# A change to a kernel

A Trainium2 kernel in Tile. Each change is traced through the code before it is run; then its result is given, and at the end why.

## The inputs

From the reference program:

~~~python
D_MODEL = 1024
BATCH = 1
SEQ = 512
DEPTH = 2
N_META = 16
CHUNK = 64
EPS = 1e-6
HG_HEADS = 4
HG_DIM = 128
HG_WIDTH = HG_HEADS * HG_DIM
RET_HEADS = 4
RET_DK = 32
RET_DV = 64
RET_QK_WIDTH = RET_HEADS * RET_DK
RET_V_WIDTH = RET_HEADS * RET_DV
ROPE_BASE = 10000.0
LRU_WIDTH = 256
LRU_BLOCKS = 4
LRU_BLOCK = LRU_WIDTH // LRU_BLOCKS
LRU_CONV = 4
LRU_C = 8.0
D_MIX = HG_WIDTH + RET_V_WIDTH + LRU_WIDTH
IN_SIZES = (HG_WIDTH, HG_WIDTH, HG_WIDTH, HG_WIDTH,
            RET_QK_WIDTH, RET_QK_WIDTH, RET_V_WIDTH, RET_V_WIDTH,
            LRU_WIDTH, LRU_WIDTH)
IN_COLS = sum(IN_SIZES)
IN_SPLITS = tuple(int(s) for s in np.cumsum(IN_SIZES)[:-1])
D_FF = 2816
FFN_CONV = 3
N_MIXERS = 2
N_ATTN_LAYERS = (DEPTH + 1) // 2
N_GMLP_LAYERS = DEPTH // 2
DIFF_HEADS = 8
DIFF_HEAD_DIM = D_MODEL // DIFF_HEADS // 2
DIFF_V_DIM = 2 * DIFF_HEAD_DIM
DIFF_QK_WIDTH = DIFF_HEADS * 2 * DIFF_HEAD_DIM
DIFF_V_WIDTH = DIFF_HEADS * DIFF_V_DIM
Q_BLOCK = 128
GMLP_GROUPS = 8
def setup_inputs(seed=0):
    out = dict(first_inputs(seed))
    for name, value in second_inputs(seed + 1).items():
        if name != "x":
            out[name + "_2"] = value
    return out
def setup_inputs(seed=0):
    import zlib
    import numpy as np
    out = dict(_drawn_inputs(seed))
    spreads = {}
    factors = {'lru_gate_a_b': 6.231, 'lru_gate_i_b': 4.59}
    for name, (base, spread) in spreads.items():
        noise = np.random.default_rng([zlib.crc32(name.encode()), seed]).standard_normal(out[name].shape)
        drawn = base * np.exp(spread * noise) if base else spread * noise
        out[name] = __import__('jax').numpy.asarray(drawn.astype(out[name].dtype))
    for name, factor in factors.items():
        out[name] = (out[name] * factor).astype(out[name].dtype)
    return out
~~~

## The kernel

This version passes the check below. Parts that the changes do not touch are left out, as marked.

~~~python
import math
from contextlib import ExitStack, contextmanager
import numpy as np
import concourse.bass as bass
import concourse.tile as tile
from concourse import mybir
F32 = mybir.dt.float32
F32R = mybir.dt.float32r
AF = mybir.ActivationFunctionType
ALU = mybir.AluOpType
AX = mybir.AxisListType
PSUM = bass.MemoryType.PSUM
P = 128
D = 1024
KD = D // P
# ... lines 16 to 24 left out
PGROUPS = ((0, 2), (2, 4), (4, 7), (7, 11))
# ... lines 26 to 40 left out
W1_ORDER = _w1_order()
AOUT_ORDER = (4, 5, 6, 7, 0, 1, 2, 3)
_COLS = {}
def _layout_cols():
    n = 0
    for name, c in (
        [(f"{a}{l}", KD) for l in range(2) for a in ("norm_mix_g", "norm_ffn_g", "ffn1_norm", "mix_norm", "ffn2_norm")]
        + [("final_norm_g", KD)]
# ... lines 49 to 52 left out
        + [("q_norm", 1), ("k_norm", 1), ("subln", 1), ("lamq1", 1), ("lamk1", 1), ("lamq2", 1), ("lamk2", 1),
           ("gmlp_b_in", 16), ("gmlp_b_out", KD), ("ln_g", 16), ("ln_b", 16)]
# ... lines 55 to 58 left out
NCOLS = _layout_cols()
# ... lines 60 to 63 left out
class WStream:
# ... lines 65 to 72 left out
        self.items, self.parts = [], []
        self.slot_of, self.taken = {}, set()
        self.half_of, self.held = {}, {}
# ... lines 76 to 79 left out
    def item(self, ap, stage=None):
        self.items.append([ap, stage, 0])
        return len(self.items) - 1
    def part(self, key, src, n, a=0, sums=(), wide=False):
        for o, x, y in sums:
            for t in (o, x, y):
                self.items[t][2] += 1
        self.items[src][2] += 2
        self.parts.append((key, src, a, n, sums, wide))
    def add(self, key, ap, stage=None, wide=False):
        n = ap.shape[1]
        t = self.item(ap, stage)
        for a in range(0, n, n if wide else self.HALF):
            self.part(key, t, n if wide else min(n - a, self.HALF), a, (), wide)
# ... lines 94 to 99 left out
    def add_pair(self, key, quad, stage):
        st = {}
        def get(n, i):
            if n not in st:
                st[n] = self.item([quad[j] for j in i] if isinstance(i, tuple) else quad[i], stage)
            return st[n]
        def step(n):
            k = key + (n,)
            if n == 0:
                self.part(k, get("11", 0), 1024, 0, (), True)
            elif n == 1:
                self.part(k, get("s", (1, 2)), 1024, 0, (), True)
            elif n == 2:
                self.part(k, st["11"], 1024, 0, ((st["11"], st["11"], st["s"]),), True)
            elif n == 3:
                self.part(k, get("12", 3), 1024, 0, (), True)
            elif n == 4:
                self.part(k, get("21", (1, 0)), 1024, 0, (), True)
            elif n == 5:
                self.part(k, st["12"], 1024, 0, ((st["12"], st["12"], st["11"]),), True)
            else:
                self.part(k, get("22", 2), 1024, 0, (), True)
# ... lines 122 to 128 left out
    def close_stage(self):
        assert all(s < self.RAW for s in self.taken) and all(h < 2 * self.SPLIT for h in self.held)
        del self.raws[self.RAW:], self.his[self.SPLIT:], self.los[self.SPLIT:]
        self.stage = None
    def _oldest(self, free):
        return min(free, key=lambda x: self.used_at.get(x, -1))
    def _load(self, upto=None):
        while self.n_load < min(len(self.items), upto or len(self.items)):
            ap, stage, _ = self.items[self.n_load]
            own = stage is not None and stage == self.stage
# ... lines 139 to 142 left out
            s = min(extra or free, key=lambda x: self.used_at.get(("r", x), -1))
            self.taken.add(s)
            self.slot_of[self.n_load] = s
            if isinstance(ap, list):
# ... lines 147 to 165 left out
    def _hi(self):
        if self.n_hi >= len(self.parts):
            return False
        key, src, a, n, sums, wide = self.parts[self.n_hi]
        if any(t not in self.slot_of for t in [src] + [t for o in sums for t in o]):
            self._load()
            if any(t not in self.slot_of for t in [src] + [t for o in sums for t in o]):
                return False
        w = 1024 if wide else self.HALF
        own = self.stage is not None and self.items[src][1] == self.stage
# ... lines 176 to 182 left out
        hs = min(free, key=lambda f: max(self.used_at.get(("h", h), -1) for h in f))
# ... lines 184 to 191 left out
        hi = self.his[hs[0] // 2][:, c:c + n]
        self.nc.scalar.activation(out=hi, in_=self._tile(src)[:, a:a + n], func=AF.Copy)
        self._drop(src)
# ... lines 195 to 197 left out
    def _lo(self):
        key, src, a, n, sums, wide = self.parts[self.n_lo]
        hs = self.half_of[self.n_lo]
        c = (hs[0] % 2) * self.HALF
        hi, lo = self.his[hs[0] // 2][:, c:c + n], self.los[hs[0] // 2][:, c:c + n]
        self.nc.vector.tensor_tensor(lo, self._tile(src)[:, a:a + n], hi.bitcast(F32), ALU.subtract)
        self._drop(src)
# ... lines 205 to 214 left out
    def prime(self, n=None):
        self._load(n)
    def prepare(self):
        self._ahead()
    def get(self, key):
        assert self.parts[self.i][0] == key, (key, self.parts[self.i][0])
        while self.i < len(self.parts) and self.parts[self.i][0] == key:
            self._ahead()
            while self.n_lo <= self.i:
                assert self.n_hi > self.n_lo, (key, self.parts[self.n_hi][0], self.taken)
                self._lo()
            i = self.i
            n, hs = self.parts[i][3], self.half_of.pop(i)
            c = (hs[0] % 2) * self.HALF
            self.i += 1
            yield self.his[hs[0] // 2][:, c:c + n], self.los[hs[0] // 2][:, c:c + n], n // P
            for h in hs:
                del self.held[h]
                self.age += 1
                self.used_at["h", h] = self.age
class Model:
    def __init__(self, tc, io):
        assert set(self.MERGE) == set(range(KD))
        self.tc, self.nc, self.io = tc, tc.nc, io
        self.pending_norm = None
        self.later = []
        self.rest = []
        self.n_s = 4
        self.slabwise = False
        self.budget = 0.0
        self.table, self.table_load, self.table_users = None, None, []
    def col(self, name, j=0):
        c, n = _COLS[name]
# ... lines 248 to 261 stand in the diff
            mybir.DependencyInfo(mybir.DependencyClass.NoSync, mybir.DependencyReason.DATA), reason="activation tables")
    def act(self, out, a, f, **k):
        want = TABLES.get(f)
        if want is not None and want != self.table:
            load = self.nc.scalar.preload_act_table_set(want)
            for i in self.table_users:
                self.after(load, i)
            self.table, self.table_load, self.table_users = want, load, []
        i = self.nc.scalar.activation(out=out, in_=a, func=f, **k)
        if want is not None:
            self.after(i, self.table_load)
            self.table_users.append(i)
    def mm(self, out, lhsT, rhs, start=True, stop=True, **k):
# ... lines 275 to 281 stand in the diff
    def unit(self, key, x, new=None, ps=None, first=True, final=True):
        if ps is None:
            ps = new() if new else self.new_g()
        parts = self.parts(ps)
        k, last = 0, self.ws.slabs(key) - 1
        for hi, lo, n in self.ws.get(key):
            for j in range(n):
                wh, wl = hi[:, j * P:(j + 1) * P], lo[:, j * P:(j + 1) * P]
                xh, xl = x(k)
                for ww, xx, a, b in (
                        (wh, xh, first and k == 0, False), (wh, xl, False, False), (wl, xh, False, final and k == last)):
                    for o, c in parts:
                        self.mm(o, ww, xx[:, c], start=a, stop=b)
                k += 1
                if self.slabwise:
                    self.advance(self.budget)
            if self.budget and k <= last and not self.slabwise:
                self.advance(self.budget)
        if self.pending_norm is not None:
            f, self.pending_norm = self.pending_norm, None
            f()
# ... lines 303 to 308 stand in the diff
            return t[:, 0, :] if self.T == T2 else t
        return self.psum.tile([P, 512], F32, tag="g", name="g", bufs=4)
    def new_g2(self):
        return self.new_s(), self.new_s()
    def new_s(self):
        return self.psum.tile([P, 512], F32, tag="s", name="s", bufs=self.n_s)
    def hv(self, k):
        return self.h[k][:, T1 - self.T:T1]
    def parts(self, ps):
        if self.T == T2:
            return [(ps, slice(0, T2))]
        n = self.T // 2
        a, b = ps if isinstance(ps, tuple) else (ps[:, 0, :], ps[:, 1, :])
        return [(a[:, 0:n], slice(0, n)), (b[:, 0:n], slice(n, 2 * n))]
# ... lines 323 to 333 left out
    STEPS = ((0, "a", True), (1, "c", True), (4, "a", False), (2, "b", True), (5, "a", False), (3, "c", False),
# ... lines 335 to 337 left out
    def slot(self, k, s, lo=False):
        n = self.T // 2
        if s < 4:
            t = (self.xlo if lo else self.xhi)[2 * k + s // 2]
            c = s % 2
        else:
            t = self.tx[k][{(4, 0): 0, (5, 0): 0, (4, 1): 2, (5, 1): 2, (6, 0): 1, (6, 1): 1}[s, int(lo)]]
            c = int(lo) if s == 6 else s - 4
        return t[:, c * n:(c + 1) * n]
    def slots(self, k, s, lo=False):
        n = self.T // 2
        t = (self.xlo if lo else self.xhi)[2 * k + s // 2] if s < 4 else self.tx[k][2 * int(lo)]
        return t[:, 0:2 * n]
    def prep_first(self, k, g, ng):
        n = self.T // 2
        a, b = self.hv(k)[:, 0:n], self.hv(k)[:, n:2 * n]
# ... lines 354 to 357 left out
        self.tt(d, a, b, ALU.subtract)
        self.act(self.slot(k, 0), a, AF.Copy, scale=ng)
        self.act(self.slot(k, 1), d, AF.Copy, scale=g)
        self.stt(self.slot(k, 0, True), a, ng, self.slot(k, 0).bitcast(F32), ALU.mult, ALU.subtract)
        self.stt(self.slot(k, 1, True), d, g, self.slot(k, 1).bitcast(F32), ALU.mult, ALU.subtract)
    def prep_second(self, k, g1, g2):
        n = self.T // 2
        h1, h2, t4 = self.hv(k), self.hv(k + 4), self.shared(12, name="t4")[:, 0:n]
        b2, t = (self.np.tile([P, T1], F32, tag=t, name="ops", bufs=1)[:, 0:2 * n] for t in ("nx", "nw"))
        self.act(b2, h2, AF.Copy, scale=g2)
        self.stt(t[:, n:2 * n], h1[:, n:2 * n], g1, b2[:, n:2 * n], ALU.mult, ALU.subtract)
        self.stt(t[:, 0:n], h1[:, 0:n], g1, t[:, n:2 * n], ALU.mult, ALU.subtract)
        self.act(self.slots(k, 4), t, AF.Copy)
        self.tt(t4, b2[:, 0:n], t[:, 0:n], ALU.subtract)
        self.tt(self.slots(k, 4, True), t, self.slots(k, 4).bitcast(F32), ALU.subtract)
        self.act(self.slot(k, 6), t4, AF.Copy)
        self.act(self.slots(k, 2), h2, AF.Copy, scale=g2)
        self.tt(self.slot(k, 6, True), t4, self.slot(k, 6).bitcast(F32), ALU.subtract)
    def prep_third(self, k, g2):
        self.stt(self.slots(k, 2, True), self.hv(k + 4), g2, self.slots(k, 2).bitcast(F32), ALU.mult, ALU.subtract)
    def prep_pair(self, m, gname, late=False):
        g = lambda j: self.col(gname, j)
        rest = []
        if m < 4:
            self.prep_first(m, g(m), self.ncols[:, _COLS[gname][0] + m:_COLS[gname][0] + m + 1])
        else:
            self.prep_second(m - 4, g(m - 4), g(m))
            rest.append(lambda: self.prep_third(m - 4, g(m)))
        rest.append(lambda: self.prep_sq(m))
# ... lines 387 to 391 left out
    def pair_step(self, key, n, ps):
        s, _, start = self.STEPS[n]
        w = self.T // 2
        for wh, wl, _ in self.ws.get(key + (n,)):
            for e in range(2):
                o = ps[:, e, 0:w]
                for k in range(4):
                    c = slice((4 * e + k) * P, (4 * e + k + 1) * P)
                    xh, xl = self.slot(k, s), self.slot(k, s, True)
                    self.mm(o, wh[:, c], xh, start and k == 0, False, skip_group_check=not start)
                    self.mm(o, wh[:, c], xl, False, False, skip_group_check=not start)
                    self.mm(o, wl[:, c], xh, False, k == 3, skip_group_check=not start)
# ... lines 404 to 407 left out
        if n == 4 and self.pending_norm is not None:
            f, self.pending_norm = self.pending_norm, None
            f()
        elif self.later:
            self.later.pop(0)()
    def xg(self, k):
        return self.xhi[k], self.xlo[k]
    def prep(self, k, gname):
        self.prep_x(k, gname)
# ... lines 417 to 423 stand in the diff
        if k == 0:
            self.act(self.ssq[:, 0:T], self.hv(k), AF.Square)
        else:
            self.act(sq[:, 0:T], self.hv(k), AF.Square)
            self.tt(self.ssq[:, 0:T], self.ssq[:, 0:T], sq[:, 0:T], ALU.add)
    def finish_norm(self):
        parts = self.parts(self.new_s() if self.T == T2 else (self.new_s(), self.new_s()))
        self.means(parts, self.ones_d, self.ssq[:, 0:self.T])
        self.rsqrt_parts(self.rstd, parts)
    def means(self, parts, ones, src):
        n = src.shape[1]
        hi, lo = (self.np.tile([P, T1], F32R, tag=t, name="nsplit", bufs=1)[:, 0:n] for t in ("nw", "nx"))
        self.split(src, hi, lo)
        for o, c in parts:
            self.mm(o, ones, hi[:, c], True, False)
            self.mm(o, ones, lo[:, c], False, True)
    def rsqrt_parts(self, out, parts):
        n = max(c.stop for _, c in parts)
# ... lines 442 to 444 left out
            self.act(x[:, c], o, AF.Identity, scale=-0.5, bias=self.halfeps)
            self.act(out[:, c], o, AF.Ln, bias=self.eps)
        self.act(out[:, 0:n], out[:, 0:n], AF.Exp, scale=-0.5)
        self.act(w[:, 0:n], out[:, 0:n], AF.Square)
        self.tt(w[:, 0:n], w[:, 0:n], x[:, 0:n], ALU.mult)
        self.stt(out[:, 0:n], w[:, 0:n], 1.5, out[:, 0:n], ALU.add, ALU.mult)
    def units(self):
# ... lines 452 to 458 stand in the diff
            self.pair_units((0, l, 0), io["w1_up"][l], io["w1_down"][l])
        for l in range(DEPTH):
            self.pair_units((1, l, 1), io["w2a_up"][l], io["w2a_down"][l])
            if l == 0:
                for g in range(2):
                    for n, kind in enumerate("qkv"):
                        for kp in range(4):
                            ws.add((1, l, kind, g, kp), io["wa_in"][2 * n + g, kp])
                for half, order in enumerate((AOUT_ORDER, range(KD))):
                    for n in range(4):
                        t = ws.item(io["wa_out"][half, n])
                        for i in range(2):
                            ws.part((1, l, "aout", order[2 * n + i], half), t, 512, 512 * i)
            else:
                for n in range(4):
                    for kp in range(4):
                        ws.add((1, l, "gv", n, kp), io["wg_v"][n, kp])
                for half in range(2):
                    for j in range(8):
                        ws.add((1, l, "gu", half * 8 + j), io["wg_u"][half * 8 + j])
                    for m in range(KD):
                        ws.add((1, l, "gout", half, m), io["wg_out"][m, half])
            self.pair_units((1, l, 2), io["w2b_up"][l], io["w2b_down"][l])
    def pair_seq(self):
        seq = []
        for gi, (a, b) in enumerate(PGROUPS):
            for p in range(a, b):
                late = list(range(KD)) if gi and p == a else []
                for n in range(7):
                    seq.append(("step", p, n))
                    if n > 1 and late:
                        seq.append(("down", gi - 1, late.pop(0)))
                seq += [("down", gi - 1, m) for m in late]
        return seq + [("down", len(PGROUPS) - 1, m) for m in range(KD)]
    def pair_units(self, key, up, down):
        step = {}
        for what, n, m in self.pair_seq():
            if what == "step":
                if m == 0:
                    step[n] = self.ws.add_pair(key + ("pair", n), up[n], key)
                step[n](m)
            else:
                a, b = PGROUPS[n]
                self.ws.add(key + ("down", n, m), down[m][:, 2 * a * P:2 * b * P], key, wide=True)
    def run(self):
        tc, nc, io = self.tc, self.nc, self.io
        with ExitStack() as ctx:
            cp = ctx.enter_context(tc.tile_pool(name="const", bufs=1))
            hp = ctx.enter_context(tc.tile_pool(name="h", bufs=1))
            wp = ctx.enter_context(tc.tile_pool(name="w", bufs=1))
            self.np = ctx.enter_context(tc.tile_pool(name="norm", bufs=1))
            self.h = [hp.tile([P, T1], F32, name=f"h{k}") for k in range(KD)]
            self.xhi = [hp.tile([P, T1], F32R, name=f"xhi{k}") for k in range(KD)]
            self.xlo = [hp.tile([P, T1], F32R, name=f"xlo{k}") for k in range(KD)]
# ... lines 513 to 515 left out
            self.cols = cp.tile([P, NCOLS], F32, name="cols")
# ... lines 517 to 520 left out
            self.one_d = cp.tile([P, 1], F32, name="one_d")
            self.ident = cp.tile([P, P], F32, name="ident")
            self.perm = cp.tile([P, P], F32, name="perm")
            self.tri = cp.tile([P, P], F32, name="tri")
            self.neg = cp.tile([P, P], F32, name="neg")
            self.ws = WStream(nc, wp)
            self.units()
            self.T, self.block = T1, 1
# ... lines 529 to 540 stand in the diff
            nc.vector.memset(self.lneps, LNEPS)
            nc.gpsimd.memset(self.one_d, 1.0 / D)
            self.block1()
            self.T, self.block = T2, 2
            self.block2()
    def block1(self):
# ... lines 547 to 553 stand in the diff
            v = self.np.tile([P, T1], F32, tag="nx", name="nx", bufs=1)[:, 0:P]
            if n < 2:
                self.nc.vector.memset(v, 1.0 / (D, P)[n])
            else:
                self.nc.gpsimd.dma_start(v, self.io["sq"][4])
            self.act(t, v, AF.Copy)
        self.pending_norm = self.finish_norm
        for l in range(DEPTH):
            with tc.tile_pool(name="psm1", bufs=1, space=PSUM, reuse_waits="tile") as self.psum:
                self.mixer1(l)
            self.ffn1(l)
    def ffn1(self, l):
        tc, nc = self.tc, self.nc
        key = (0, l, 0)
        nextg = f"norm_mix_g{l + 1}" if l + 1 < DEPTH else None
# ... lines 569 to 572 left out
        with self.ffn_pools() as fp:
# ... lines 574 to 579 left out
            self.ws.open_stage(key, fp, 4, 2)
            chain = {c: self.psum.tile([P, 2, 512], F32, name="chain" + c) for c in "acb"}
            ahead = {}
            first, second, both = slice(pad, pad + w), slice(pad + w, pad + n_in), slice(pad, pad + n_in)
            r = self.rstd
            def conv(p, f):
                y = []
                for e, kind in enumerate(("gate", "val")):
                    t, j = u[:, e, f, :], e * KF + 2 * p + f
                    y.append(fp.tile([P, T1], F32, tag="y" + kind, name="y", bufs=1 + e)[:, 0:n_out])
                    self.act(y[e], t[:, lead:lead + n_out], AF.Identity, scale=self.col(cw, 2 * 44 + j), bias=self.col(f"ffn_conv_b{l}", j))
                    self.stt(y[e], t[:, lead - 1:lead - 1 + n_out], self.col(cw, 44 + j), y[e], ALU.mult, ALU.add)
                    self.stt(y[e], t[:, lead - 2:lead - 2 + n_out], self.col(cw, j), y[e], ALU.mult, ALU.add)
# ... lines 593 to 596 left out
            for what, n, m in self.pair_seq():
                if what == "step":
# ... lines 599 to 603 left out
                    elif m == 3:
                        self.tt(u[:, :, 0, first], b, ev[0], ALU.subtract)
                    elif m == 4:
                        self.tt(u[:, :, 1, second], a, ev[1], ALU.subtract)
                    elif m == 5:
                        self.tt(u[:, :, 0, second], c, ev[2], ALU.subtract)
                        self.tt(u[:, :, 0, both], u[:, :, 0, both], self.each(r[:, 0:n_in]), ALU.mult)
                        conv(n, 0)
                    else:
                        self.tt(u[:, :, 1, second], u[:, :, 1, second], self.each(r[:, w:n_in]), ALU.mult)
                        self.tt(u[:, :, 1, first], a, self.each(r[:, 0:w]), ALU.mult)
                        conv(n, 1)
                        chain["a"], chain["b"] = chain["b"], chain["a"]
                else:
                    self.T = n_out
                    hm = self.hv(m)
# ... lines 620 to 628 left out
            self.ws.close_stage()
        self.n_s = 4
        self.pending_norm = self.finish_norm if nextg else self.finish_both
    @contextmanager
    def ffn_pools(self):
        with self.tc.tile_pool(name="psf", bufs=1, space=PSUM, reuse_waits="tile") as self.psum, \
                self.tc.tile_pool(name="ffn", bufs=1, reuse_waits="tile") as fp:
# ... lines 636 to 639 left out
    def down_unit(self, key, n, m, ghi, glo):
        for hi, lo, slabs in self.ws.get(key + ("down", n, m)):
            for c in self.token_parts():
                ps = self.new_s()[:, 0:c.stop - c.start]
                self.down_slabs(ps, c, n, hi, lo, 0, slabs, slabs, ghi, glo)
                yield ps, c
    def token_parts(self):
        T = self.T
        return [slice(0, T)] if T == T2 else [slice(0, T // 2), slice(T // 2, T)]
    def down_slabs(self, ps, c, n, hi, lo, a, b, slabs, ghi, glo):
        for k in range(a, b):
            wh, wl = hi[:, k * P:(k + 1) * P], lo[:, k * P:(k + 1) * P]
            xh, xl = (g[(PGROUPS[n][0] + k // 2) % 4][:, k % 2, c] for g in (ghi, glo))
            self.mm(ps, wh, xh, k == 0, False)
            self.mm(ps, wh, xl, False, False)
            self.mm(ps, wl, xh, False, k == slabs - 1)
    def down_ahead(self, key, n, places, ghi, glo):
        units = {}
        for m, place in enumerate(places):
            get = self.ws.get(key + ("down", n, m))
            hi, lo, slabs = next(get)
            parts = []
            for i, c in enumerate(self.token_parts()):
                ps = (self.new_s() if place is None else place[:, i, :])[:, 0:c.stop - c.start]
                self.down_slabs(ps, c, n, hi, lo, 0, slabs - 2, slabs, ghi, glo)
                parts.append((ps, c))
            units[m] = get, hi, lo, slabs, parts
        def rest(get, hi, lo, slabs, parts):
            for ps, c in parts:
                self.down_slabs(ps, c, n, hi, lo, slabs - 2, slabs, slabs, ghi, glo)
                yield ps, c
            assert next(get, None) is None
        return {m: rest(*u) for m, u in units.items()}
    def prep_both(self, m):
        hm, gf = self.hv(m), self.col("final_norm_g", m)
# ... lines 675 to 681 stand in the diff
        if m < 4:
            self.prep_first(m, g(m), self.ngains[:, m:m + 1])
        else:
            self.prep_second(m - 4, g(m - 4), g(m))
            self.prep_third(m - 4, g(m))
        for s, scale in ((self.ssq[:, 0:T2], 1.0), (self.ssq2, gf)):
            if m == 0:
                self.act(s, hm, AF.Square, scale=scale)
            else:
                sq = self.np.tile([P, T1], F32, tag="sq", name="sq", bufs=1)[:, 0:T2]
                self.act(sq, hm, AF.Square, scale=scale)
                self.tt(s, s, sq, ALU.add)
    def finish_both(self):
        r, t = self.rstd[:, 0:T2], self.ssq2
        r1 = self.np.tile([P, T1], F32, tag="sq", name="rstd1", bufs=1)[:, 0:T2]
        ps, ps2 = self.new_s(), self.new_s()
# ... lines 698 to 704 left out
        def stream(k):
            hm = self.hv(k)
            self.later.append(lambda: self.stt(hm, hm, self.col("final_norm_g", k), r1, ALU.mult, ALU.mult))
        for k in range(KD):
# ... lines 709 to 716 left out
    def ffn2(self, l, which, nextg):
# ... lines 718 to 720 left out
        with self.ffn_pools() as fp:
# ... lines 722 to 725 left out
            self.ws.open_stage(key, fp, 4, 2)
            chain = {c: self.psum.tile([P, 2, 512], F32, name="chain" + c) for c in "acb"}
            r = self.rstd[:, 0:T2]
            for what, n, m in self.pair_seq():
                if what == "step":
# ... lines 731 to 735 left out
                    elif m == 3:
                        self.tt(y[:, :, 0, 0:w], b, ev[0], ALU.subtract)
                    elif m == 4:
                        self.tt(y[:, :, 1, w:], a, ev[1], ALU.subtract)
                    elif m == 5:
                        self.tt(y[:, :, 0, w:], c, ev[2], ALU.subtract)
# ... lines 742 to 751 left out
                else:
                    hm = self.hv(m)
                    for ps, _ in self.down_unit(key, n, m, ghi, glo):
                        self.stt(hm, ps, 0.5, hm, ALU.mult, ALU.add)
                    if n == len(PGROUPS) - 1:
                        if nextg is None:
                            nc.sync.dma_start(self.io["out"][m], hm)
# ... lines 759 to 762 left out
            self.ws.close_stage()
        self.n_s = 4
        if nextg:
            self.pending_norm = self.finish_norm
    def start(self, gen, name):
        self.streams.append([gen, next(gen, None), name])
    def step(self, s):
        s[1] = next(s[0], None)
        if s[1] is None:
# ... lines 772 to 774 left out
    def advance(self, budget):
        for s in list(self.streams):
            first = True
            while s[1] is not None and self.ready(s):
                kind, cost = s[1][:2]
                if (kind == "T" and not first) or (budget <= 0 and cost > 0):
                    break
                budget -= cost
                first = False
                self.step(s)
    def until(self, *flag):
        while flag not in self.flags:
            assert self.streams
            self.advance(1000.0)
    def finish_streams(self):
        while self.streams:
# ... lines 791 to 802 stand in the diff
        self.act(e1, e1, AF.Exp)
        self.tt(m, e0, e1, ALU.add)
        self.nc.vector.reciprocal(r, m)
        self.tt(e0, e0, r, ALU.mult)
        self.tt(e1, e1, r, ALU.mult)
        self.tt(e1, e0, e1, ALU.add)
        self.tt(self.lbv, e1, e0, ALU.subtract)
        self.ts(self.lbm, self.lbv, -1.0, ALU.mult, 1.0, ALU.add)
        self.ts(e1, self.lbm, 1e-18, ALU.max)
        self.act(self.lbc1, e1, AF.Ln)
        self.c8, self.nc8 = p.tile([P, 4], F32, name="c8"), p.tile([P, 4], F32, name="nc8")
# ... lines 814 to 820 stand in the diff
        self.nc.vector.reciprocal(s, s)
        self.tt(s, s, e, ALU.mult)
        self.tt(s2, s, s, ALU.mult)
        self.nc.vector.memset(q, 1.0 / 17)
        for n in (15, 13, 11, 9, 7, 5, 3, 1):
            self.tt(q, q, s2, ALU.mult)
            self.ts(q, q, 1.0 / n, ALU.add)
        self.tt(q, q, s, ALU.mult)
        self.ts(lam, lam, -1.0, ALU.mult, 0.0, ALU.max)
        self.stt(self.nc8, q, 2.0, lam, ALU.mult, ALU.add)
        self.ts(self.nc8, self.nc8, 8.0, ALU.mult)
        self.ts(self.c8, self.nc8, -1.0, ALU.mult)
    MERGE = (0, 1, 2, 3, 6, 7, 4, 5)
    def mixer1(self, l):
        tc, nc, io = self.tc, self.nc, self.io
        self.streams = []
        self.flags = set()
        with ExitStack() as ctx:
            self.mx = mx = ctx.enter_context(tc.tile_pool(name="mix", bufs=1, reuse_waits="tile"))
            self.on = {k: mx.tile([P, T1], F32, tag="on", name="on", bufs=KD + 1) for k in self.MERGE}
            self.maskl = mx.tile([P, NMASK], F32, name="maskl")
            self.gw = mx.tile([P, 2, 2, P], F32, name="gw")
            nc.gpsimd.dma_start(self.maskl, io["maskl"])
            nc.gpsimd.memset(self.gw, 0.0)
            for b in range(4):
                r, c = (b % 2) * 64, b // 2
                nc.gpsimd.dma_start(self.gw[r:r + 64, :, c, r:r + 64], io["gatew"][l, b])
            raw = {}
            mhi, mlo, gated = {}, {}, []
            self.budget = 2.5
            n_out = T1 if l + 1 < DEPTH else TC
            late = slice(T1 - n_out, T1)
            for n, (kind, j, _) in enumerate(W1_ORDER):
                gate = kind in ("hg", "ly", "rg")
# ... lines 855 to 861 stand in the diff
                    t = mx.tile([P, T1], F32, tag="h" + kind, name="h" + kind, bufs=2)
                    self.scaled(t, 0, ps)
                    raw[kind] = t
                    if kind == "v":
                        if l == 0 and j == 0:
                            self.lb_setup()
                        self.start(self.hgrn(l, j, raw["f"], raw["q"], raw["v"]), f"head{j}")
                elif kind == "lx":
# ... lines 870 to 872 left out
                    raw[kind, j] = t
                    if j == 1:
                        self.start(self.lru(l, raw["lx", 0], raw["lx", 1]), "lru")
                elif kind in ("rq", "rk", "rv"):
                    t = mx.tile([P, T1], F32, tag=kind, name=kind, bufs=2 if kind == "rv" else 1)
                    self.tt(self.tv(t), self.pv(ps), self.tv(self.rstd), ALU.mult)
                    raw[kind, j] = t
                    if kind == "rv" and j == 1:
                        self.start(self.retention(l, raw["rq", 0], raw["rk", 0], raw["rv", 0], raw["rv", 1]), "ret")
                else:
                    t = mx.tile([P, T1], F32, tag="gate", name="gate", bufs=2)[:, 0:n_out]
                    self.tt(self.tv(t), self.pv(ps), self.tv(self.rstd, late.start), ALU.mult)
                    self.act(t, t, AF.Gelu_apprx_tanh if kind == "ly" else AF.Silu)
                    k = {"hg": 0, "rg": 4, "ly": 6}[kind] + j
                    self.until("on", k)
                    o = self.on[k][:, late]
                    if kind == "ly":
                        self.tt(o, o, t, ALU.mult)
                    else:
                        g = self.col(f"hg_norm_g{l}" if kind == "hg" else f"ret_norm_g{l}")
                        self.stt(o, o, g, t, ALU.mult, ALU.mult)
                    gated.append(k)
# ... lines 895 to 899 left out
            for m in range(KD):
                ps = self.unit((0, l, "out", m), lambda k: (mhi[self.MERGE[k]], mlo[self.MERGE[k]]))
                hm = self.hv(m)
                self.tt(self.tv(hm), self.pv(ps), self.tv(hm), ALU.add)
                self.prep_pair(m, f"norm_ffn_g{l}")
            self.pending_norm = self.finish_norm
    LEFT = ("hq", "hq", "hv", "hv", "K", "K", "Q", "Q")
    def merge(self, ks, mhi, mlo, late):
        for k in ks:
            mhi[k] = self.mx.tile([P, T1], F32R, tag=self.LEFT[len(mhi)], name="mhi", bufs=2)[:, late]
            mlo[k] = self.mx.tile([P, T1], F32R, tag="on", name="mlo", bufs=KD + 1)[:, late]
# ... lines 911 to 917 left out
    def hgrn(self, l, hd, z, q, v):
# ... lines 919 to 928 left out
        self.stt(K, z, 0.0, t, ALU.max, ALU.add)
        self.stt(z, z, 0.0, t, ALU.min, ALU.subtract)
# ... lines 931 to 933 left out
        else:
            self.act(K, K, AF.Exp, scale=-1.0, bias=self.lbc1[:, hd:hd + 1])
            self.ts(z, z, self.lbm[:, hd:hd + 1], ALU.mult, self.lbv[:, hd:hd + 1], ALU.add)
        self.act(q, q, AF.Silu)
        self.stt(Q, q, P ** -0.5, z, ALU.mult, ALU.mult)
# ... lines 939 to 942 left out
        for j, c in enumerate(tok):
            nc.tensor.transpose(ps2[:, c] if j < 4 else ps3[0:16, 0:P], v[:, c], self.ident)
# ... lines 945 to 949 left out
        for c in tok[:4]:
            self.mm(pd[:, c], K[:, c], q[:, c])
# ... lines 952 to 956 left out
        for m in LEVELS:
# ... lines 958 to 964 left out
            if m <= 8:
                for j in range(4):
                    self.mm(chunks(ps[:, 64 * j:64 * j + 64], m), K[:, tok[j]], Qv[:, j * w:(j + 1) * w, 1, :])
                self.mm(chunks(ps[0:16, 256:264], m), K[:, tok[4]], Qv[:, 4 * w:, 1, :])
                if m == 1:
                    self.mm(ps[0:16, 264:280], K[:, tok[4]], q[:, tok[4]])
# ... lines 971 to 974 left out
            else:
                for b in range(w):
                    r = 2 * m * b
                    for j in range(4):
                        c = j * P + r
                        self.mm(ps[r:r + m, j * m:(j + 1) * m], K[:, c:c + m], Q[:, c + m:c + 2 * m])
# ... lines 981 to 997 left out
        ps = self.new_s()
        for c in tok[:4]:
            nc.tensor.transpose(ps[:, c], K[:, c], self.ident)
# ... lines 1001 to 1004 left out
        for c in tok[:4]:
            self.mm(pk[:, c], kT[:, c], vT[:, c])
        st = mx.tile([P, 512], F32, tag="st", name="st", bufs=1)
        self.act(st[:, 0:P], pk[:, 0:P], AF.Copy)
        for j in range(1, 4):
            self.stt(st[:, tok[j]], st[:, tok[j - 1]], G[:, j:j + 1], pk[:, tok[j]], ALU.mult, ALU.add)
        yield "T", 0.1
        po, po2 = self.new_s(), self.new_s()
        for j in range(5):
            c = slice(j * P, min(T1, (j + 1) * P))
            out = po[:, c] if j < 4 else po2[:, 0:16]
            if j < 4:
                self.mm(out, vT[:, c], sc[:, c], True, j == 0)
            else:
                self.mm(out, vT[0:16, 512:640], st16, True, False)
            if j:
                self.mm(out, st[:, (j - 1) * P:j * P], Q[:, c], False, True)
        o = self.on[hd]
        sq, r = tmp("E", 1), tmp("nr", 1)
        self.act(o[:, 0:512], po, AF.Copy)
        self.act(o[:, 512:528], po2[:, 0:16], AF.Copy)
        self.act(sq, o, AF.Square)
        self.flags.add(("o", hd))
        yield "T", 2.0
        parts = self.two_parts()
        self.means(parts, self.ones_h, sq)
# ... lines 1031 to 1033 left out
    def lru(self, l, x0, x1):
# ... lines 1035 to 1038 left out
        for c, x in enumerate((x0, x1)):
# ... lines 1040 to 1042 left out
            self.act(t, x[:, 4:4 + T1], AF.Identity, scale=self.col(cw, 6 + c), bias=self.col(f"lru_conv_b{l}", c))
            for w in range(3):
                self.stt(t, x[:, 1 + w:1 + w + T1], self.col(cw, 2 * w + c), t, ALU.mult, ALU.add)
            y.append(t)
        for c in range(2):
            yield "T", 0.0
            for n, (lst, bias) in enumerate(((r, "gate_a_b"), (g, "gate_i_b"))):
                t = tmp(((8, 4), (2, 1))[n][c])
                for ps, cc in self.two_parts():
                    self.mm(ps, self.gw[:, n, c, :], y[c][:, cc])
                    self.act(t[:, cc], ps, AF.Sigmoid, bias=self.col(f"{bias}{l}", c))
                lst.append(t)
        th = []
        for c in range(2):
            yield "V", 2.0
            t = (x0, x1)[c][:, 4:4 + T1]
            self.act(t, r[c], AF.Tanh, scale=self.nc8[:, 2 * l + c:2 * l + c + 1])
            th.append(t)
        for c in range(2):
# ... lines 1062 to 1066 left out
            self.stt(w, th[c], 1.0, d, ALU.add, ALU.mult)
            self.stt(d, w, -2.0, d, ALU.add, ALU.mult)
# ... lines 1069 to 1076 left out
    def retention(self, l, rq, rk, v0, v1):
        mx, nc = self.mx, self.nc
        def tmp(name, bufs=1, n=T1):
            return mx.tile([P, n], F32, tag=name, name=name, bufs=bufs)
        yield "V", 0.0
        tables = [[tmp(("rope", "hq")[n], 2) for _ in range(2)] for n in range(2)]
        for n in range(2):
            for i in range(2):
                nc.gpsimd.dma_start(tables[n][i], self.io["rope"][n][:, i * T1:(i + 1) * T1])
        for (cos, sin), x in zip(tables, (rq, rk)):
# ... lines 1087 to 1089 left out
            for ps, c in parts:
                self.mm(ps, self.perm, x[:, c])
# ... lines 1092 to 1097 left out
        for n, x in enumerate((v0, v1)):
            yield "I", 0.0
            ps, ps2 = self.new_s(), self.new_s()
            for j in range(4):
                nc.tensor.transpose(ps[:, j * P:(j + 1) * P], x[:, j * P:(j + 1) * P], self.ident)
            nc.tensor.transpose(ps2[0:16, 0:P], x[:, 512:528], self.ident)
# ... lines 1104 to 1106 left out
            vt.append(t)
# ... lines 1108 to 1111 left out
        ps = self.new_s()
        for c in tok[:4]:
            nc.tensor.transpose(ps[:, c], kr[:, c], self.ident)
# ... lines 1115 to 1117 left out
        ps = self.new_s()
        for pair in range(2):
            r = slice(64 * pair, 64 * pair + 64)
            for j, c in enumerate(tok[:4]):
                self.mm(ps[r, c], kT[:, j * P + 64 * pair:j * P + 64 * pair + 64], vt[pair][:, c])
# ... lines 1123 to 1126 left out
        def scores(hh):
# ... lines 1128 to 1130 left out
            for j, c in enumerate(tok):
                self.mm(ps[:, c] if j < 4 else ps2[0:16, 0:16], kr[hr, c], qr[hr, c])
            self.tt(chunks(sT[:, 0:512]), chunks(ps), each(self.tri), ALU.mult)
            self.tt(sT[0:16, 512:528], ps2[0:16, 0:16], self.tri[0:16, 0:16], ALU.mult)
            return sT
        def outputs(pair, sTs):
            o, r = self.on[4 + pair], slice(64 * pair, 64 * pair + 64)
            po, po2 = self.new_s(), self.new_s()
            for j, c in enumerate(tok):
                n = 16 if j == 4 else P
                out = po2[:, 0:16] if j == 4 else po[:, c]
                for e, sT in enumerate(sTs):
                    er = slice(64 * e, 64 * e + 64)
                    self.mm(out[er, :], vt[pair][0:n, j * P + 64 * e:j * P + 64 * e + 64], sT[0:n, c], True, j == 0)
                if j:
                    self.mm(out, st[r, tok[j - 1]], qr[r, c], False, True)
            self.act(o[:, 0:512], po, AF.Copy)
            self.act(o[:, 512:528], po2[:, 0:16], AF.Copy)
        def center(o):
            sq = tmp("rtmp", 2)
            parts = self.two_parts()
            self.means(parts, self.ones_b, o)
            for ps, c in parts:
                self.tt(o[:, c], o[:, c], ps, ALU.subtract)
            self.act(sq, o, AF.Square)
            return sq
        def scale(pair, sq):
            o = self.on[4 + pair]
            parts = self.two_parts()
            self.means(parts, self.ones_b, sq)
# ... lines 1161 to 1170 left out
        sq = center(self.on[4])
        outputs(1, sTs)
        yield "T", 3.8
        scale(0, sq)
        sq = center(self.on[5])
        yield "T", 2.6
        scale(1, sq)
    def tok_chunk(self, keys, new):
        pss = [new() for _ in range(4)]
        k = 0
        for n, key in enumerate(keys):
            for wh, wl, _ in self.ws.get(key):
                for t in range(4):
                    c = slice(t * P, (t + 1) * P)
                    self.mm(pss[t], self.xhi[k][:, c], wh, k == 0, False)
                    self.mm(pss[t], self.xlo[k][:, c], wh, False, False)
                    self.mm(pss[t], self.xhi[k][:, c], wl, False, k == KD - 1)
                k += 1
            if n == 1 and self.pending_norm is not None:
# ... lines 1190 to 1203 left out
    def attention(self, l):
        tc, nc = self.tc, self.nc
        self.streams, self.flags = [], set()
        with tc.tile_pool(name="attn", bufs=1, reuse_waits="tile") as self.mx:
# ... lines 1208 to 1214 left out
            for g in range(2):
                qk, rq, vt = {}, [], []
                for kind in "qkv":
                    pss = self.tok_chunk([(1, l, kind, g, kp) for kp in range(4)], self.new_g)
                    if g and kind == "q":
                        self.until("tr", 3)
                    for t in range(4):
# ... lines 1222 to 1232 left out
                        sq = mx.tile([P, 512], F32, tag="p1", name="sq", bufs=2)
# ... lines 1234 to 1251 left out
            pss = {}
# ... lines 1253 to 1265 left out
    def attn_setup(self):
        mx = self.mx
        self.lam = mx.tile([P, 1], F32, name="lam")
# ... lines 1269 to 1277 left out
        ps = self.new_s()
# ... lines 1279 to 1282 left out
    def diff_head(self, h, j, qs, ks, rq, vt, ohi, olo):
        mx, nc = self.mx, self.nc
        hc = slice(j * P, (j + 1) * P)
        def tmp(name, bufs=2, n=T2):
# ... lines 1287 to 1289 left out
        for src, dst, g in ((qs, qT, self.gq), (ks, kT, self.col("k_norm"))):
# ... lines 1291 to 1326 left out
        def ov(i, aT, o, so):
# ... lines 1328 to 1332 left out
            sq = tmp("osq", 1, P)
# ... lines 1334 to 1351 left out
        ps = self.new_s()
        for i in range(4):
            nc.tensor.transpose(ps[:, i * P:(i + 1) * P], o[:, i * P:(i + 1) * P], self.ident)
        self.act(ohi, ps, AF.Copy, scale=self.gs)
        self.stt(olo, ps, self.gs, ohi.bitcast(F32), ALU.mult, ALU.subtract)
        self.flags.add(("a", h))
    def gmlp(self, l):
        tc, nc, io = self.tc, self.nc, self.io
        self.streams, self.flags = [], set()
        with tc.tile_pool(name="gmlp", bufs=1, reuse_waits="tile") as self.mx:
# ... lines 1362 to 1385 left out
            for n in range(4):
                pss = self.tok_chunk([(1, l, "gv", n, kp) for kp in range(4)], self.new_g if n % 2 == 0 else self.new_s)
# ... lines 1388 to 1436 left out
    def gcol(self, which, j):
# ... lines 1438 to 1440 left out
        ps = self.new_s()
# ... lines 1442 to 1463 left out
def host_arrays(i):
# ... lines 1465 to 1469 left out
    a["w1_in"] = np.stack([_tiles(i["w_in"][l], order) for l in range(2)])
# ... lines 1471 to 1519 left out
    ident = np.eye(P, dtype=f)
    swap = (p // 32) * 32 + (p % 32 + 16) % 32
    perm = ident[swap]
    tri = (p[:, None] <= p[None, :]).astype(f)
    neg = np.where(p[None, :] <= p[:, None], f(0), f(-1e30)).astype(f)
# ... lines 1525 to 1554 left out
def kernel(**inputs):
# ... lines 1556 to 1560 left out
    io = {n: nc.dram_tensor(n, a.shape, F32, kind="ExternalInput").ap() for n, a in arrays.items()}
    io["out"] = nc.dram_tensor("out", (KD, P, T2), F32, kind="ExternalOutput").ap()
# ... lines 1563 to 1566 left out
~~~

## The check

Each version is built for the chip and then run in the instruction-level simulator with its race detector on. The run must end, and the outputs must be finite and agree with the reference within bounds. A version can fail by a data race, a semaphore race, a deadlock, NaN or inf, wrong values, a read of memory that it has not written, or a refusal by the build. The simulator fills memory that was never written with NaN and refuses most reads of bytes that still belong to an earlier tile. Tile gives a tile its slot at its first write; tiles of one tag take their slots in the order in which the code first writes them, while other ready work may be reordered; a deadlock over slots is found when the kernel is built. The race detector takes semaphore waits and drains, with what follows from them, as order. Queue order serves between TensorE's matmuls and transposes, except in the row-tile case below; on another engine it does not order a compute instruction's write after an earlier compute instruction's read, whatever the distance. It also counts as data races, when nothing orders them, two engines on one PSUM bank and 32-partition quadrant, reads included; two matmuls from different row tiles of one tiling mode into one bank and quadrant; and two Pool instructions in which different Q7 cores both read or both write the same 16 partitions, the cores being counted from each operand's start partition. A wait on an engine's compute instruction covers its earlier compute instructions. Most reads of SBUF or PSUM bytes last written under another tensor's name are refused, padding included.

## Change 1, to the kernel above

~~~diff
--- before.py
+++ after.py
@@ -248,14 +248,14 @@
         assert j < n
         return self.cols[:, c + j:c + j + 1]
     def tt(self, out, a, b, op):
-        self.nc.vector.tensor_tensor(out, a, b, op)
+        return self.nc.vector.tensor_tensor(out, a, b, op)
     def ts(self, out, a, s1, op0, s2=None, op1=None):
         if op1 is None:
-            self.nc.vector.tensor_scalar(out=out, in0=a, scalar1=s1, scalar2=None, op0=op0)
+            return self.nc.vector.tensor_scalar(out=out, in0=a, scalar1=s1, scalar2=None, op0=op0)
         else:
-            self.nc.vector.tensor_scalar(out=out, in0=a, scalar1=s1, scalar2=s2, op0=op0, op1=op1)
+            return self.nc.vector.tensor_scalar(out=out, in0=a, scalar1=s1, scalar2=s2, op0=op0, op1=op1)
     def stt(self, out, a, s, b, op0, op1):
-        self.nc.vector.scalar_tensor_tensor(out=out, in0=a, scalar=s, in1=b, op0=op0, op1=op1)
+        return self.nc.vector.scalar_tensor_tensor(out=out, in0=a, scalar=s, in1=b, op0=op0, op1=op1)
     def after(self, later, earlier):
         self.tc.add_manual_dep(
             later.ins, earlier.ins.name,
@@ -275,7 +275,7 @@
         self.nc.tensor.matmul(out, lhsT, rhs, start=start, stop=stop, **k)
     def split_scaled(self, src, gcol, hi, lo):
         self.act(hi, src, AF.Copy, scale=gcol)
-        self.stt(lo, src, gcol, hi.bitcast(F32), ALU.mult, ALU.subtract)
+        return self.stt(lo, src, gcol, hi.bitcast(F32), ALU.mult, ALU.subtract)
     def split(self, src, hi, lo):
         self.act(hi, src, AF.Copy)
         self.tt(lo, src, hi.bitcast(F32), ALU.subtract)
@@ -303,6 +303,24 @@
         elif self.later:
             self.later.pop(0)()
         return ps
+    def two_units(self):
+        pss = [self.new_g2(), self.new_g()]
+        for half in range(2):
+            gets = [self.ws.get((0, "first", u, half)) for u in range(2)]
+            ws = [next(g) for g in gets]
+            for j in range(4):
+                k = 4 * half + j
+                xh, xl = self.xg(k)
+                for (hi, lo, _), ps in zip(ws, pss):
+                    wh, wl = hi[:, j * P:(j + 1) * P], lo[:, j * P:(j + 1) * P]
+                    for ww, xx, a, b in ((wh, xh, k == 0, False), (wh, xl, False, False), (wl, xh, False, k == KD - 1)):
+                        for o, c in self.parts(ps):
+                            self.mm(o, ww, xx[:, c], start=a, stop=b)
+            for g in gets:
+                assert next(g, None) is None
+        f, self.pending_norm = self.pending_norm, None
+        f()
+        return pss
     def new_g(self):
         if self.block == 1:
             t = self.psum.tile([P, 2, 512], F32, tag="g", name="g", bufs=2)
@@ -417,7 +435,7 @@
         self.prep_sq(k)
     def prep_x(self, k, gname):
         T = self.T
-        self.split_scaled(self.hv(k), self.col(gname, k), self.xhi[k][:, 0:T], self.xlo[k][:, 0:T])
+        return self.split_scaled(self.hv(k), self.col(gname, k), self.xhi[k][:, 0:T], self.xlo[k][:, 0:T])
     def prep_sq(self, k):
         T = self.T
         sq = self.np.tile([P, T1], F32, tag="sq", name="sq", bufs=1)
@@ -452,7 +470,13 @@
         io = self.io
         ws = self.ws
         for l in range(DEPTH):
-            for n, (kind, j, m) in enumerate(W1_ORDER):
+            first = 0 if l else 2
+            if first:
+                ts = [ws.item(io["w1_in"][l, n]) for n in range(2)]
+                for half in range(2):
+                    for n in range(2):
+                        ws.part((0, "first", n, half), ts[n], 512, 512 * half)
+            for n, (kind, j, m) in list(enumerate(W1_ORDER))[first:]:
                 ws.add((0, l, kind, j), io["w1_in"][l, n])
             for m in range(KD):
                 ws.add((0, l, "out", m), io["w1_out"][l, m])
@@ -529,12 +553,13 @@
             nc.gpsimd.dma_start(self.cols[:, 0:KD], io["cols"][:, 0:KD])
             for k in range(KD):
                 nc.sync.dma_start(self.h[k], io["xT"][k])
-                if k == 0:
-                    self.ws.prime(1)
+                if k in (0, 2):
+                    self.ws.prime(1 + k // 2)
+            self.ws.prime(3)
+            nc.sync.dma_start(self.cols[:, KD:], io["cols"][:, KD:])
+            for n, t in enumerate((self.ident, self.perm, self.tri, self.neg)):
+                nc.sync.dma_start(t, io["sq"][n])
             self.ws.prime()
-            nc.gpsimd.dma_start(self.cols[:, KD:], io["cols"][:, KD:])
-            for n, t in enumerate((self.ident, self.perm, self.tri, self.neg)):
-                nc.gpsimd.dma_start(t, io["sq"][n])
             self.ncols = cp.tile([P, 11 * KD], F32, name="ncols")
             nc.vector.memset(self.eps, EPS)
             nc.vector.memset(self.halfeps, -0.5 * EPS)
@@ -547,7 +572,7 @@
         tc = self.tc
         self.ws.prepare()
         for k in range(KD):
-            self.prep_x(k, "norm_mix_g0")
+            self.last_x = self.prep_x(k, "norm_mix_g0")
         for k in range(KD):
             self.prep_sq(k)
         for n, t in enumerate((self.ones_d, self.ones_h, self.ones_b)):
@@ -675,7 +700,7 @@
         if m == 0:
             c0, c1 = _COLS["final_norm_g"][0], _COLS["ffn1_norm0"][0]
             self.gains, self.ngains = (t[:, c1:c1 + KD] for t in (self.cols, self.ncols))
-            self.tt(self.gains, self.cols[:, c0:c0 + KD], self.cols[:, c1:c1 + KD], ALU.mult)
+            self.after(self.tt(self.gains, self.cols[:, c0:c0 + KD], self.cols[:, c1:c1 + KD], ALU.mult), self.last_x)
             self.ts(self.ngains, self.gains, -1.0, ALU.mult)
             self.ssq2 = self.rstd[:, 0:T2]
         g = lambda j: self.gains[:, j:j + 1]
@@ -791,12 +816,12 @@
             self.advance(1000.0)
     def lb_setup(self):
         p = self.persist
-        self.ts(self.ncols, self.cols[:, 0:11 * KD], -1.0, ALU.mult)
+        early = [self.ts(self.ncols, self.cols[:, 0:11 * KD], -1.0, ALU.mult)]
         m, e0, e1, r = (p.tile([P, 4], F32, name=f"lbt{i}") for i in range(4))
         self.lbv, self.lbm, self.lbc1 = (p.tile([P, 4], F32, name=f"lbc{i}") for i in range(3))
         c0, c1 = _COLS["lb0"][0], _COLS["lb1"][0]
         x0, x1 = self.cols[:, c0:c0 + 4], self.cols[:, c1:c1 + 4]
-        self.tt(m, x0, x1, ALU.max)
+        early.append(self.tt(m, x0, x1, ALU.max))
         self.tt(e0, x0, m, ALU.subtract)
         self.tt(e1, x1, m, ALU.subtract)
         self.act(e0, e0, AF.Exp)
@@ -814,7 +839,9 @@
         lam, e, s, s2, q = (p.tile([P, 4], F32, name=f"lrt{i}") for i in range(5))
         for l in range(2):
             c = _COLS[f"lru_lambda{l}"][0]
-            self.nc.vector.tensor_copy(lam[:, 2 * l:2 * l + 2], self.cols[:, c:c + 2])
+            early.append(self.nc.vector.tensor_copy(lam[:, 2 * l:2 * l + 2], self.cols[:, c:c + 2]))
+        for i in early:
+            self.after(i, self.last_x)
         self.act(e, lam, AF.Abs)
         self.act(e, e, AF.Exp, scale=-1.0)
         self.ts(s, e, 2.0, ALU.add)
@@ -855,7 +882,9 @@
                 if gate:
                     self.T = n_out
                 x = (lambda k: (self.xhi[k][:, late], self.xlo[k][:, late])) if gate else self.xg
-                ps = self.unit((0, l, kind, j), x, self.new_g2 if n < (1 if l else 2) else None)
+                if l == 0 and n == 0:
+                    first = self.two_units()
+                ps = first[n] if l == 0 and n < 2 else self.unit((0, l, kind, j), x, self.new_g2 if n == 0 else None)
                 if kind in "fqv":
                     if kind == "f" and j >= 2:
                         self.until("v1", j - 2)
~~~

### Trace

1. The hunks, in order.
   - `tt`, `ts`, `stt`, `split_scaled` and `prep_x` now return the instruction.
   - `two_units` is new. It takes PSUM from `new_g2` (two tiles of tag "s") and `new_g` (one two-bank tile of tag "g"), and interleaves two weight units in halves.
   - `units` registers two items and four parts `(0, "first", n, half)` for layer 0 and skips the first two `W1_ORDER` entries.
   - `run` reorders the weight primes and moves the `cols` tail and the four square matrices from the gpsimd queue to the sync queue.
   - `block1` keeps `last_x`.
   - `prep_both` and `lb_setup` add NoSync edges on `last_x`.
   - `mixer1` uses `two_units` for n = 0 and n = 1 of layer 0; the `new_g2` choice becomes `n == 0`.

2. Do the returns alter any arithmetic? `tt` returns the result of `tensor_tensor`. `after` reads `later.ins` and `earlier.ins.name`. `act` already uses `i = self.nc.scalar.activation(...)` with `self.after(i, ...)`, so builder calls on ScalarE return an object with `.ins`. The vector builders are used here the same way, `tensor_copy` included. `.then_inc` chained on `nc.vector.reduce_sum` in the language's own example shows that vector builders return an instruction object. `ts` returns in both branches, and `stt` and `split_scaled` return too. `prep_x` passes it on.

3. Do the registered parts meet `get` in the same order? Registration for l = 0 is half 0: (first,0,0), (first,1,0); then half 1: (first,0,1), (first,1,1). `two_units` makes `gets` for u = 0, 1 in each half and calls `next` on them in turn.
   - `get` is a generator, so its assert `self.parts[self.i][0] == key` runs at the first `next`. At half 0, u = 0, i = 0 matches; `self.i += 1` runs before the `yield`, so for u = 1, i = 1 matches.
   - After the matmuls, `next(g, None)` resumes generator 0. It frees its halves and tests `self.parts[self.i][0] == key` with i = 2, key (first,0,1) against (first,0,0). These differ, so it ends and returns None. Generator 1 does likewise.
   - Half 1: i = 2 and 3 match. After it, i = 4 is `(0, 0, kind, j)` of `W1_ORDER[2]`, so the generators end.
   
   The asserts hold.

4. Two parts are held at once. Could the stream run out of halves? `get` calls `_ahead` and then asserts `self.n_hi > self.n_lo` inside the loop over `n_lo <= i`. `down_ahead` holds several wide parts open across `next(get)` in the same way. One 512-wide part takes one half `self.HALF`; `part(..., 512, 512*half)` gives n = 512, and `add` for other items cuts at `self.HALF`, while `c = (hs[0] % 2) * self.HALF` and a wide tile is 1024 with two halves, so HALF is 512. The pool counts RAW and SPLIT sit in left-out lines. Even SPLIT = 1 gives two halves, enough for two held parts. Raw slots: both items must be resident together through four parts; item 0 is dropped only at part 2 and item 1 at part 3. RAW of at least 2 is required. The pair sums need several raws (`st["11"]`, `st["s"]`), though those may have stage extras. `prime(3)` names three items before the full prime; `_load` stops or not in left-out lines when `free` is empty.

5. Does the item's use count match? `part` adds 2 per part to `items[src][2]`, so each of the two items gets 4: two `_hi` drops and two `_lo` drops. The `wa_out` code forms parts from one item the same way, `ws.part(..., t, 512, 512 * i)`. `io["w1_in"][l, n]` is the AP that `add` used, with `ap.shape[1]` = KD·P = 1024 since the unit covers KD slabs. Item order 0, 1 is also the need order.

6. Are the matmuls right? For half 0, j = 0..3 gives k = 0..3; half 1 gives k = 4..7. Slab j of the half is weight slab k, because part a = 512·half. `xg(k)` returns full `xhi[k]`, `xlo[k]`, with T = T1 in block 1. Starts occur at k == 0 with `wh, xh`, and stops at k == 7 with `wl, xh`. `parts(ps)` with a tuple gives `a[:, 0:264]` and `b[:, 0:264]` (T1 = 528), and with a "g" tile gives `ps[:, 0, :]`, `ps[:, 1, :]`. Four accumulation groups are open at once.
   
   The Trainium skill's PSUM page says a second `first_mm` in one bank and quadrant clears the first group's bits. Here each group has its own 2 KiB bank: two "s" tiles [P,512] F32 and the two halves of [P,2,512]. No sharing, so sums survive.

7. Does PSUM still fit and free? The "g" tag is 2 × 2 banks and the "s" tag `n_s` = 4, eight banks in all. `two_units` holds two "s" and one "g". `pending_norm` is `finish_norm`, called after the matmuls. In block 1 it asks two more `new_s()` for the means: four "s" in all, within four bufs. These release after `rsqrt_parts` reads them. Before the change, n = 0 and n = 1 both used `new_g2` (`n < 2`) for l = 0, with `unit` calling the pending norm at the end of the first unit; that was four "s" at most similarly.
   
   Then the consumers: `self.scaled(t, 0, ps)` or the like needs `self.rstd`. `f()` has run by then, in `two_units`, so rstd is written before either read.
   - n = 0: ps is a tuple; n = 1: ps is a "g" tile, as n ≥ 2 units already were.
   - n = 2: `self.new_g2 if n == 0 else None` gives None, so `new_g`, the second "g" slot.
   - l = 1, n = 0: `new_g2`; n = 1: None. Same as `n < 1`.

8. Could `later` or `slabwise` matter? `two_units` skips `self.advance(self.budget)`. `self.streams` is empty until the "v" unit starts `hgrn`, and n = 0, 1 precede that unless kind at n ≤ 1 is "v". `raw["f"], raw["q"], raw["v"]` all are needed at the start of the stream, so at least three units come first. No advance is lost. A gate at n = 0 or 1 would set `self.T = n_out`; for l = 0, n_out = T1, so even that changes nothing.

9. Moved DMAs: `cols[:, KD:]`, ident, perm, tri and neg on `nc.sync`. Plain loads are legal on HWDGE. Source `io["sq"][n]` is [P,P] F32, no cast. Their readers come later and Tile orders them through the tile history. `block1` still reads `io["sq"][4]` by gpsimd. The first `cols[:, 0:KD]` load stays on gpsimd before `prep_x`. The two loads write disjoint columns.
   
   The X-bar hazards do not arise; nothing transposes by DMA.

10. Primes. `k in (0, 2)`: `prime(1)` at k = 0, `prime(2)` at k = 2, then `prime(3)`, then `prime()`. `_load(upto)` runs while `n_load < min(len, upto)`, so each adds one item. All loads target distinct raw slots. If slots are fewer, the loop must leave when none is free, as `prime()` with no bound does now over far more items than slots.

11. NoSync edges: can one form a cycle? `last_x` is the VectorE `stt` writing `xlo[7]` in `block1`, traced first. The later instructions in `lb_setup` come after it in trace order, on the same engine. `prep_both` runs in the last ffn1, later still. The edge points from later to earlier always. `self.last_x` is set before `mixer1`, so the attribute exists. `early` holds `ts`, one `tt`, and two `tensor_copy`: all non-None. The `lam` copy loop finishes before `for i in early`, and `self.act(e, lam, ...)` follows.
    
    NoSync gives no semaphore, but data dependencies of those instructions are traced as before.

12. `ncols` is written in `lb_setup` at the first "v" unit, and read in `prep_pair` afterwards; unchanged.
    
    Does the norm write `nw`/`nx` tags while a `block1` `nx` tile is live? `means` uses "nw", "nx" as before, with ones tiles already copied out. The call merely moves one unit later.

13. Weighing. The riskiest new access is two weight parts held at once out of two resident raw items, with the slot counts in left-out lines; the order in `units` against the `get` assert closes the printed side, and `down_ahead` holds more. PSUM banks are disjoint, the norm precedes its readers, and the edges run forward. No printed line yields a failure; the forecast is that the version passes.

Verdict before the run: it passes the check (chance of passing: 85 in 100).

### Result

The version passed the check. It also gave the right result on a Trainium2 chip.

## Why change 1 passed

A near version deadlocked:

~~~text
DeadlockException: Deadlock detected!
Tile s_323 (needed by I-329, InstMatmult from kernel.py::275) is waiting for a slot of tag 's' (without tag= or offset=, a tile's tag is its name) of pool 'psm1' (bufs=4); all of that tag's slots are held by s_218, s_219, s_220, s_221.
Tile g_585 (needed by I-589, InstMatmult from kernel.py::275) is waiting for a slot of tag 'g' (without tag= or offset=, a tile's tag is its name) of pool 'psm1' (bufs=2); all of that tag's slots are held by g_350, g_481.
If the tiles on a line above must be live at the same time, raise bufs= for their tag or give some of them another tag.
  line 1592, in kernel: with _tile.TileContext(nc) as tc:
~~~

From that version to this one:

~~~diff
--- before.py
+++ after.py
@@ -305,5 +305,5 @@
         return ps
     def two_units(self):
-        pss = [self.new_g2() for _ in range(2)]
+        pss = [self.new_g2(), self.new_g()]
         for half in range(2):
             gets = [self.ws.get((0, "first", u, half)) for u in range(2)]
@@ -581,5 +581,5 @@
                 self.nc.vector.memset(v, 1.0 / (D, P)[n])
             else:
-                self.nc.sync.dma_start(v, self.io["sq"][4])
+                self.nc.gpsimd.dma_start(v, self.io["sq"][4])
             self.act(t, v, AF.Copy)
         self.pending_norm = self.finish_norm
~~~

The tight place is the four "s" slots of pool `psm1`. `two_units` holds both units' sums across its matmul loops and only then calls `f()`, which is `finish_norm`. At `self.T == T1` that takes `(self.new_s(), self.new_s())`. The sums can be evacuated only with `self.rstd`, as in `self.tt(self.tv(t), self.pv(ps), self.tv(self.rstd), ALU.mult)`, and `finish_norm` produces `rstd`.

`pss = [self.new_g2(), self.new_g()]` keeps this right: two "s" tiles and one "g" tile for the sums, leaving two "s" slots for the norm, 2 + 2 = 4.

The near version wrote `[self.new_g2() for _ in range(2)]`, so the sums held all four. The message fits: `s_323`, wanted by a matmul, waits while `s_218` to `s_221` hold every slot. Likely these are the two units' sums and `s_323` is the norm's first tile. Their readers wait for `rstd`, and `rstd` waits for `s_323`. The "g" line is likely a consequence, since the later "g" sums need `rstd` too.

The rule comes from the message (a tile waits until a slot of its tag is free), the cycle from the code. The near version's other difference, the queue that loads `sq` 4, plays no part in the message.

The trace in hindsight. The forecast was right. Step 7 decided it: two "s" tiles for the sums, then two more for `finish_norm`, "four "s" in all, within four bufs", and `rstd` written before either read. It is also right that the earlier code never held more than four, because `unit` ran the norm after the first unit's two.

Step 13 put the greatest risk in the two weight parts held at once; the near version shows that the slot count of step 7 was the tighter place. Steps 4 and 10 rested on left-out lines for the raw slot count and the loop exit of `_load`; the pass settles both for this build. The chip result shows the right output there as well.

To carry over. When a change interleaves units so that their PSUM tiles stay live until a later step yields what their readers need, count that step's own tiles of the same tag against `bufs` together with the held ones.
